# A change to a kernel

A Trainium2 kernel in raw Bass. Each change is traced through the code before it is run; then its result is given, and at the end why.

## The inputs

From the reference program:

~~~python
D_MODEL = 1024
BATCH = 1
SEQ = 128
DEPTH = 2
DEC_BATCH = 1
DEC_SEQ = 128
PAST_LEN = 128
GRID_W = 64
BR_WIDTH = 512
N_BRANCH = 3
RET_HEADS = 4
RET_DK = BR_WIDTH // RET_HEADS
RET_DV = BR_WIDTH // RET_HEADS
RET_CHUNK = 128
NA_HEADS = 4
NA_HD = BR_WIDTH // NA_HEADS
NA_ROWS = 8
NA_COLS = 16
NA_QBLOCK = 16
NA_KBLOCK = 32
CTX_QBLOCK = 128
HG_HEADS = 4
HG_DK = BR_WIDTH // HG_HEADS
HG_DV = BR_WIDTH // HG_HEADS
HG_CHUNK = 32
ROPE_BASE = 10000.0
D_FF = 2816
N_EXPERTS = 8
TOP_K = 2
N_DENSE = (DEPTH + 1) // 2
N_MOE = DEPTH // 2
N_MOD = 6
EPS = 1e-6
F_MIN = 1e-30
NEG_INF = -1e30
D_IN = 12 * BR_WIDTH + N_BRANCH * D_MODEL
SPLITS = [BR_WIDTH * i for i in range(1, 13)]
F32 = jnp.float32
kernel_name = 'hybrid_prefix_diffusion_trunk_step'
_drawn_inputs = setup_inputs
def setup_inputs(seed: int = 0) -> dict:
    key = jax.random.key(seed)
    ks = jax.random.split(key, 24)
    D, W = D_MODEL, BR_WIDTH
    def n(k, shape, s):
        return s * jax.random.normal(k, shape, F32)
    hh = jnp.arange(RET_HEADS, dtype=F32)
    gamma_logit = jnp.log1p(-(2.0 ** (-5.0 - hh))) + (5.0 + hh) * jnp.log(2.0)
    return {
        'x_prompt': n(ks[0], (BATCH, SEQ, D), 1.0),
        'x_sample': n(ks[1], (DEC_BATCH, DEC_SEQ, D), 1.0),
        'c': n(ks[2], (DEC_BATCH, D), 1.0),
        'cache_na_k': n(ks[3], (DEC_BATCH, DEPTH, PAST_LEN, NA_HEADS, NA_HD), 1.0),
        'cache_na_v': n(ks[4], (DEC_BATCH, DEPTH, PAST_LEN, NA_HEADS, NA_HD), 1.0),
        'state_ret': n(ks[5], (DEC_BATCH, DEPTH, 2, RET_HEADS, RET_DK, RET_DV), 1.0),
        'state_hgrn': n(ks[6], (DEC_BATCH, DEPTH, 2, HG_HEADS, HG_DK, HG_DV), 0.5),
        'c_ctx': n(ks[7], (D,), 1.0),
        'w_mod': n(ks[8], (DEPTH, D, N_MOD * D), 0.5 * D ** -0.5),
        'b_mod': n(ks[9], (DEPTH, N_MOD * D), 0.02),
        'norm_g': 1.0 + n(ks[10], (DEPTH, 4, D), 0.02),
        'w_in': n(ks[11], (DEPTH, D, D_IN), D ** -0.5),
        'ret_decay': gamma_logit + n(ks[12], (DEPTH, 2, RET_HEADS), 0.1),
        'na_rpb': n(ks[13], (DEPTH, NA_HEADS, 2 * NA_ROWS - 1, 2 * NA_COLS - 1), 0.1),
        'hg_lb': n(ks[14], (DEPTH, 2, HG_HEADS * HG_DK), 0.1),
        'hg_norm': 1.0 + n(ks[15], (DEPTH, HG_HEADS * HG_DV), 0.02),
        'w_br': n(ks[16], (DEPTH, N_BRANCH, W, D), W ** -0.5),
        'w_o': n(ks[17], (DEPTH, D, D), D ** -0.5),
        'w_ffn_gu': n(ks[18], (N_DENSE, D, 2 * D_FF), D ** -0.5),
        'w_ffn_down': n(ks[19], (N_DENSE, D_FF, D), D_FF ** -0.5),
        'w_router': n(ks[20], (N_MOE, D, N_EXPERTS), D ** -0.5),
        'w_exp_gu': n(ks[21], (N_MOE, N_EXPERTS, D, 2 * D_FF), D ** -0.5),
        'w_exp_down': n(ks[22], (N_MOE, N_EXPERTS, D_FF, D), D_FF ** -0.5),
    }
def setup_inputs(seed=0):
    import zlib
    import numpy as np
    out = dict(_drawn_inputs(seed))
    spreads = {}
    factors = {}
    for name, (base, spread) in spreads.items():
        noise = np.random.default_rng([zlib.crc32(name.encode()), seed]).standard_normal(out[name].shape)
        drawn = base * np.exp(spread * noise) if base else spread * noise
        out[name] = jnp.asarray(drawn.astype(out[name].dtype))
    for name, factor in factors.items():
        out[name] = (out[name] * factor).astype(out[name].dtype)
    return out
~~~

## The kernel

This version passes the check below. Parts that the changes do not touch are left out, as marked.

~~~python
from contextlib import ExitStack
import numpy as np
import concourse.bass as bass
from concourse import mybir
F32 = mybir.dt.float32
R32 = mybir.dt.float32r
I32 = mybir.dt.int32
U32 = mybir.dt.uint32
ALU = mybir.AluOpType
ACT = mybir.ActivationFunctionType
AX_X = mybir.AxisListType.X
P = 128
D = 1024
KD = D // P
W = 512
H = 4
HD = W // H
L = 2
E = 8
# ... lines 20 to 24 left out
GRID_W, NA_COLS = 64, 16
EPS, F_MIN = 1e-6, 1e-30
SLOTS = 3
SLAB = KD * 2 * FS + 2 * D
UNIT = 2048
NPART = SLAB // UNIT
NLEV = 7
CONST_W = {"ident": P, "cos": HD, "sin": HD, "above": P, "below": P, "mask_above": P, "mask_below": P,
           "ramp_up": P, "ramp_down": P, "window": P, "iota": 2 * P, "half": 2, "age": 2, "before": P, "ones": P}
# ... lines 34 to 38 left out
NCONST = _at
BR_AFTER = {13: 0, 15: 1, 17: 2}
STAGED = [0, 1, 4, 5, 7, 8, 9]
NSLAB_MOD = 12
MOD_FIRST = 4
# ... lines 44 to 50 stand in the diff
        slabs = [("mod", n // NSLAB_MOD, n % NSLAB_MOD) for n in range(L * NSLAB_MOD)]
    for j in range(NWIN):
        slabs.append(("win", l, j))
        if j in BR_AFTER:
            slabs.append(("br", l, BR_AFTER[j]))
    return slabs + [("wo", l, 0), ("skip", l, 0), ("wo", l, 1)] + [("skip", l, 1)] * (l == L - 1)
MIX_SLABS = [[key for key in layer_slabs(l) if key[0] in ("win", "br", "wo")] for l in range(L)]
MIX_UNITS = 2 * len(MIX_SLABS[0])
STEP = {key[0:1] + key[2:]: c for c, key in enumerate(MIX_SLABS[0])}
def ring_plan():
    uses, before, at, plan = [0] * SLOTS, [None] * SLOTS, 0, {}
    for l in range(L):
# ... lines 63 to 65 left out
        for key in todo:
            s = at % SLOTS
            at += 1
            if key[0] != "skip":
                plan[key] = (s, uses[s], before[s])
                uses[s] += key[0] != "ffn"
                before[s] = key
    assert at % SLOTS == 0
    return plan, before
def program(nc, x, c_t, b_mod_t, norm_t, lb_t, decay, hgn, rpb, cache_kt, cache_v, s_ret, s_hg, router, consts, levels,
            w_mod, w_in, w_br, w_o, w_ff, y, new_k, new_v, new_ret, new_hg):
    plan, before0 = ring_plan()
    per_expert = [len(range(s, NFS, SLOTS)) for s in range(SLOTS)]
    with ExitStack() as ctx:
        def sb(name, width, dt=F32):
            return ctx.enter_context(nc.sbuf_tensor(name, [P, width], dt))[:, :]
        def sem(name):
            return ctx.enter_context(nc.semaphore(name))
        def shared(whole, parts):
            with ExitStack() as first:
                a = [first.enter_context(nc.sbuf_tensor(n, [P, w], F32))[:, :] for n, w in whole]
            return a, [sb(n, w, R32) for n, w in parts]
        rings = [shared([(f"ring{s}", SLAB)], [(f"ring_lo{s}", SLAB)]) for s in range(SLOTS)]
        ring, ring_lo = [r[0][0] for r in rings], [r[1][0] for r in rings]
        x_sb = sb("x_sb", 2 * D).rearrange("p (g c) -> p g c", g=2)
        gkt = "p (g k t) -> p g k t"
        h_hi, h_lo = (sb(n, 2 * D, R32).rearrange(gkt, g=2, k=KD) for n in ("h_hi", "h_lo"))
        wide = sb("wide", 2 * D)
        xn = wide.rearrange("p (g c) -> p g c", g=2)
        stage = wide.rearrange("p (b g c) -> p b g c", b=2, g=2)
        merged = xn
        h32 = wide.rearrange(gkt, g=2, k=KD)
        (rv_hi, rg_hg), (w_hi0,) = shared([("rv_hi", 2 * W), ("rg_hg", 2 * W)], [("w_hi0", UNIT)])
        w_hi1 = sb("w_hi1", UNIT, R32)
        bt_hi, bt_lo = (v.rearrange("p (g k t) -> p g k t", g=2, k=4) for v in (w_hi1[:, 0:D], w_hi1[:, D:2 * D]))
        (nv, state_out), (w_hi2,) = shared([("nv", 2 * W), ("state_out", 2 * W)], [("w_hi2", UNIT)])
        w_hi = [w_hi0, w_hi1, w_hi2]
        m_hi = [r[:, 2 * UNIT:3 * UNIT] for r in ring_lo]
        rv_hi = rv_hi.rearrange("p (g c) -> p g c", g=2)
        rg_hg = rg_hg.rearrange("p (g c) -> p g c", g=2)
        nv = nv.rearrange("p (g c) -> p g c", g=2)
        gate = sb("gate", 2 * D)
        gates = gate.rearrange("p (g c) -> p g c", g=2)
# ... lines 109 to 115 stand in the diff
        kdec = u1[:, 2 * D:3 * D].rearrange("p (d c) -> p d c", d=2)
        ratt = u1[:, 3 * D:4 * D].rearrange(ght, g=2, h=H)
        qdec = u1[:, 4 * D:5 * D].rearrange("p (d h t) -> p d h t", d=2, h=H)
        rope = u1[:, 5 * D:6 * D].rearrange("p (b c) -> p b c", b=2)
        nqT, nkT = (u2[:, i * D:(i + 1) * D].rearrange(ght, g=2, h=H) for i in (0, 1))
        lg1 = u2[:, 2 * D:3 * D].rearrange("p (h s t) -> p h s t", h=H, s=2)
        lg0 = u2[:, 3 * D:3 * D + W].rearrange("p (h t) -> p h t", h=H)
        pT0 = u2[:, 3 * D + W:4 * D].rearrange("p (h t) -> p h t", h=H)
        pT1 = u2[:, 4 * D:5 * D].rearrange("p (s h t) -> p s h t", s=2, h=H)
        hq, f_pre, f_suf, k_f, k_b, f_sufx = (u1[:, i * D:(i + 1) * D] for i in range(6))
        b_prex, q_lev, k_lev = (u2[:, i * D:(i + 1) * D] for i in range(3))
        hatt = u2[:, 4 * D:5 * D]
        act_s = u[:, 0:2 * W].rearrange("p (t c) -> p t c", t=2)[:, :, 0:FS]
        act_v = u[:, D:2 * D].rearrange("p (b t c) -> p b t c", b=2, t=2)
        act_hi, act_lo = (v.rearrange("p (t j m) -> p t j m", t=2, j=2) for v in (act_hi, act_lo))
        e_out = u[:, 3 * D:11 * D]
        br_ = sb("br", 2 * D)
# ... lines 133 to 138 left out
        state0 = sb("state0", 2 * W).rearrange("p (d h c) -> p d h c", d=2, h=H)
        cache = sb("cache", 2 * W)
        ckT = cache[:, 0:W].rearrange("p (h t) -> p h t", h=H)
        cv = cache[:, W:2 * W]
        over_out = cache
        level_mask = sb("level_mask", 8 * P, I32).rearrange("p (v t) -> p v t", v=8)
        con = sb("con", NCONST)
        hgn_sb = sb("hgn_sb", W)
        rout_w = sb("rout_w", KD * E).rearrange("p (k e) -> p k e", k=KD)
        cond = sb("cond", KD * 2).rearrange("p (k g) -> p k g", k=KD)
# ... lines 149 to 155 stand in the diff
        lbw = sb("lbw", 6 * 8).rearrange("p (n c) -> p n c", n=6)
        lb = sb("lb", L * 8).rearrange("p (l n) -> p l n", l=L)
        olb = sb("olb", L * 8).rearrange("p (l n) -> p l n", l=L)
        dec = sb("dec", L * 8)
        lgw = sb("lgw", 2 * L * 8).rearrange("p (n c) -> p n c", n=2)
        lg = sb("lg", L * 8).rearrange("p (l d h) -> p l d h", l=L, d=2)
        kd = sb("kd", L * 8).rearrange("p (l d h) -> p l d h", l=L, d=2)
# ... lines 163 to 181 left out
        count = sb("count", E, I32)
        r1 = sb("r1", 2 * E).rearrange("p (g e) -> p g e", g=2)
        ps = ctx.enter_context(nc.psum_tensor("ps", [P, 8, 512], F32))
# ... lines 185 to 190 left out
        slab_in = [sem(f"slab_in{s}") for s in range(SLOTS)]
        part_in = [[sem(f"part{p}_in{s}") for s in range(SLOTS)] for p in range(NPART)]
# ... lines 193 to 202 left out
        cond_ready = sem("cond_ready")
# ... lines 204 to 209 left out
        declog_ready = sem("declog_ready")
        lg_ready = sem("lg_ready")
        kdx_ready = sem("kdx_ready")
        kdexp_ready = sem("kdexp_ready")
# ... lines 214 to 219 stand in the diff
        mod_rest = sem("mod_rest_ready")
        mod_ready = sem("mod_ready")
        sq_ready = sem("sq_ready")
        ms_ready = sem("ms_ready")
# ... lines 224 to 265 left out
        mix_hi = sem("mix_hi_ready")
        mix_lo = sem("mix_lo_ready")
        mix_half = sem("mix_half_used")
# ... lines 269 to 328 left out
        def released(key):
            kind, l, i = key
            return {"mod": (mod_done, NSLAB_MOD * l + i + 1), "win": (win_done, NWIN * l + i + 1),
                    "br": (pr_done, 6 * l + 2 * i + 2), "wo": (wo_done, 2 * l + i + 1),
                    "ffn": (down_done, i + 1)}[kind]
# ... lines 334 to 340 stand in the diff
        part_used = (gua_done, gu_done, down_done)
        def part_loaded(p, e, i):
            return part_in[p][i % SLOTS], e * (16 * per_expert[i % SLOTS]) + 16 * (i // SLOTS + 1)
        @block.sync
        def _(sp):
            source = {"win": w_in, "br": w_br, "wo": w_o, "ffn": w_ff}
            def load(key):
                s, _, before = plan[key]
                if before is not None and before[0] != "ffn":
                    sp.wait_ge(*released(before))
                if key[0] == "ffn":
                    if before[0] == "ffn":
                        load_parts(0, key[2], before[2] + 1)
                    else:
                        load_parts(0, key[2], None, 0, NPART - 1)
                        if key[2] == SLOTS - 1:
# ... lines 357 to 360 left out
                src = w_mod[key[1] * NSLAB_MOD + key[2]] if key[0] == "mod" else source[key[0]][key[1], key[2]]
                sp.dma_start(ring[s][:, 0:src.shape[1]], src).then_inc(slab_in[s], 16)
            def last_parts(l, n):
                sp.wait_ge(wo_done, 2 * l + 2)
                for i in range(SLOTS):
                    load_parts(n, i, None, NPART - 1, NPART)
            def load_parts(n, i, used, first=0, end=NPART):
                for p in range(first, end):
                    if used is not None:
                        sp.wait_ge(part_used[p], used)
                    part = slice(p * UNIT, (p + 1) * UNIT)
                    sp.dma_start(ring[i % SLOTS][:, part], w_ff[n, i][:, part]).then_inc(part_in[p][i % SLOTS], 16)
            for l in range(L):
                slabs = layer_slabs(l)
                if l == 0:
                    for s in range(SLOTS):
                        load(slabs[s])
                    with sp.Fori(1, MOD_TURNS) as t:
                        for s in range(SLOTS):
                            sp.wait_ge(mod_done, t * SLOTS + (s - SLOTS + 1))
                            sp.dma_start(ring[s][:, 0:KD * 512], w_mod[t * SLOTS + s]).then_inc(slab_in[s], 16)
                    slabs = slabs[MOD_TURNS * SLOTS:]
                for key in slabs:
                    if key[0] != "skip":
                        load(key)
# ... lines 386 to 388 left out
            for s in range(SLOTS):
# ... lines 390 to 392 left out
            def rest_of(e):
                for i in range(SLOTS, NFS):
                    load_parts(e + 1, i, e * NFS + (NFS + i - SLOTS + 1))
            with sp.Fori(0, E - 1) as e:
                rest_of(e)
                for s in range(SLOTS):
                    load_parts(e + 2, s, e * NFS + (NFS + max(i for i in range(NFS) if i % SLOTS == s) + 1))
            rest_of(E - 1)
            for q in (s_kout, s_vout, s_srout, s_shout):
                sp.wait_ge(q, 16 * L)
            sp.wait_ge(s_yout, 16)
        @block.gpsimd
        def _(pool):
            pool.dma_start(cond, c_t).then_inc(s_cond, 16)
# ... lines 407 to 410 left out
            def power(out, in_, done, n):
                pool.tensor_tensor(out, in_, con_("half")[:, 0:1].broadcast_to([P, n]), ALU.pow).then_inc(done, 1)
            for l in range(L):
# ... lines 414 to 453 left out
            pool.wait_ge(x_new, 2 * L)
            pool.dma_start(y, x_sb).then_inc(s_yout, 16)
        @block.scalar
        def _(act):
            A = nc.scalar.activation
            chain = [0]
            def pair(v):
                return v.rearrange("p (b c) -> p b c", b=2)
            def link(ins):
                chain[0] += 1
                ins.then_inc(act_step, 1)
# ... lines 465 to 471 stand in the diff
            act.wait_ge(decabs_ready, 1)
            link(A(lgw[:, 0, :], lgw[:, 0, :], ACT.Exp, scale=-1.0))
            A(lgw[:, 0, :], lgw[:, 0, :], ACT.Ln, bias=con_("ones")[:, 0:1]).then_inc(declog_ready, 1)
            act.wait_ge(kdx_ready, 1)
            A(kd, kd, ACT.Exp).then_inc(kdexp_ready, 1)
            def squares_x(l, n):
                if n == 0 and l == 0:
                    act.wait_ge(s_x, 16)
                else:
                    act.wait_ge(x_new, 2 * l + (n == 2))
# ... lines 482 to 491 stand in the diff
                    act.wait_ge(xt_done, w + g + 1)
                    for k in range(4, KD):
                        m = 0 if n == 0 else 3
                        ins = A(h32[:, g, k, :], ps[:, 5 + 2 * g, (k - 4) * P:(k - 3) * P], ACT.Identity,
                                scale=modc[:, m + 1, k, g:g + 1], bias=modc[:, m, k, g:g + 1])
                    ins.then_inc(ht_act, 1)
            def post_norm(l, n, src):
                for g in range(2):
                    ins = A(xn[:, g, :], src[g], ACT.Square, accum_out=ss[:, g:g + 1])
                ins.then_inc(sq_ready, 1)
                act.wait_ge(rs_ready, 4 * l + n + 1)
                for g in range(2):
                    ins = A(xn[:, g, :], src[g], ACT.Copy, scale=rs[:, g:g + 1])
                ins.then_inc(post_read, 1)
            def softmax(l, lgt, off, done, ready):
                act.wait_ge(done, l + 1)
                for h in range(H):
                    v = lgt[:, h] if off else lgt[:, h, :]
                    v = v.rearrange("p s t -> p (s t)") if off else v
                    ins = A(v, v, ACT.Exp, bias=negmax[:, off + h:off + h + 1],
                            accum_out=psums[:, off + h:off + h + 1])
                ins.then_inc(ready, 1)
            def panel(l, j):
                act.wait_ge(win_done, NWIN * l + j + 1)
                func = ACT.Copy
                if j in STAGED:
# ... lines 518 to 525 left out
                    if j == 7:
                        func = ACT.Silu
                elif j in (2, 10):
                    dst = [rv_hi[:, g, :] for g in range(2)]
                elif j in (3, 11):
# ... lines 531 to 533 left out
                    func = ACT.Silu
# ... lines 535 to 546 left out
                for g in range(2):
                    ins = A(dst[g], ps[:, 2 * (j % 2) + g, :], func)
                ins.then_inc(win_read, 1)
            def input_hi(l, n):
                for g in range(2):
                    act.wait_ge(ht_dve, 4 * l + n + g + 1)
                    act.wait_ge(ht_act, 4 * l + n + g + 1)
                    A(h_hi[:, g], h32[:, g], ACT.Copy).then_inc(h_hi_ready, 1)
            def mix_split(l, m):
                if m >= MIX_UNITS:
                    return
                key, half, b, count = mix_unit(l, m)
                s, u, _ = plan[key]
                act.wait_ge(slab_in[s], 16 * (u + 1))
                if m >= SLOTS:
# ... lines 562 to 567 stand in the diff
                A(bt_hi.rearrange("p g k t -> p g (k t)"), ps[:, bank:bank + 2, :], ACT.Copy).then_inc(brt_hi, 1)
            def split(p, e, i, count):
                act.wait_ge(*part_loaded(p, e, i))
                if count is not None:
                    act.wait_ge(part_used[p], count)
                A(w_hi[p], ring[i % SLOTS][:, p * UNIT:(p + 1) * UNIT], ACT.Copy).then_inc(hi_ready[p], 1)
            def gather_hi(e):
                act.wait_ge(gather_done, e + 1)
                for b in range(2):
                    A(h_hi[:, 0, 4 * b:4 * b + 4, :].rearrange("p k m -> p (k m)"), ps[:, 2 + b, :], ACT.Copy)\
                        .then_inc(gather_read_act, 1)
            def ffn(tiles, e, last, first=False):
                base = e * NFS
                for i in range(NFS):
# ... lines 582 to 585 left out
                    if not (i == 0 and first):
                        act.wait_ge(act_ready, base + i)
                    A(act_s[:, 0:tiles, :], ps[:, 4:4 + tiles, 0:FS], ACT.Silu).then_inc(sil_ready, 1)
# ... lines 589 to 593 left out
                    A(act_hi[:, 0:tiles].rearrange("p t j m -> p t (j m)"), ps[:, 6:6 + tiles, 0:FS], ACT.Copy)\
                        .then_inc(acth_ready, 1)
                    split(2, e, i, None if i == 0 and first else base + i)
# ... lines 597 to 602 left out
            def expert(e, last):
                base = e * NFS + NFS
                rows_out = e_out[:, bass.ds(e * D, D)].rearrange("p (b c) -> p b c", b=2)
                def read_sums():
                    act.wait_ge(down_done, base + NFS)
                    A(rows_out, ps[:, 0:2, :], ACT.Copy).then_inc(acc_read, 1)
                n = act.value_load(count[0:1, bass.ds(e, 1)])
                with act.If(n > P):
                    act.wait_ge(over_gather_done, e + 1)
                    A(h_hi[:, 1].rearrange("p (b k) m -> p b (k m)", b=2), ps[:, 4:6, :], ACT.Copy)
                    A(weighT[:, 0], ps[:, 6, 0:2 * P].rearrange("p (g m) -> p g m", g=2), ACT.Copy).then_inc(over_read_act, 1)
                    ffn(2, e + 1, last)
                    read_sums()
                    A(pair(over_out), ps[:, 2:4, :], ACT.Copy).then_inc(over_acc_read, 1)
                    if not last:
                        gather_hi(e + 1)
                with act.Else():
                    act.sem_inc(over_read_act, 1)
                    act.sem_inc(over_acc_read, 1)
                    ffn(1, e + 1, last)
# ... lines 623 to 628 stand in the diff
                for d in range(2):
                    for h in range(H):
                        A(ratt[:, d, h, :], con_(("above", "below")[d]), ACT.Exp, scale=lg[:, l, d, h:h + 1])
                        ins = A(q_dec[:, d, h, :], con_(("ramp_up", "ramp_down")[d]), ACT.Exp,
                                scale=lg[:, l, d, h:h + 1])
                ins.then_inc(exps_ready, 1)
# ... lines 635 to 645 stand in the diff
                    mix_split(l, m)
                for j in range(NWIN):
                    c = STEP["win", j]
                    mix_split(l, 2 * c + 3)
# ... lines 650 to 658 left out
                    if j == 6:
# ... lines 660 to 662 left out
                        A(state_out.rearrange("p (b c) -> p b c", b=2), ps[:, 4:6, :], ACT.Copy).then_inc(rst_read, 1)
# ... lines 664 to 667 left out
                    if j in (9, 10):
# ... lines 669 to 671 left out
                        A(dst, ps[:, 6:8, :], ACT.Sigmoid).then_inc(t_read_act, 1)
                act.wait_ge(ho_done, l + 1)
                for g in range(2):
                    for h in range(H):
                        ins = A(f_pre[:, (4 * g + h) * HD:(4 * g + h + 1) * HD], ps[:, 6 + g, h * HD:(h + 1) * HD], ACT.Square,
# ... lines 677 to 679 left out
                A(q_lev.rearrange("p (b c) -> p b c", b=2), ps[:, 4:6, :], ACT.Copy).then_inc(ks_read, 1)
                act.wait_ge(hst_done, l + 1)
                act.wait_ge(s_srout, 16 * (l + 1))
                A(state_out.rearrange("p (b c) -> p b c", b=2), ps[:, 4:6, :], ACT.Copy).then_inc(hst_read, 1)
                branch_hi(l, 2, 6)
                mix_split(l, MIX_UNITS - 3)
                for g in range(2):
                    act.wait_ge(mt_done, 2 * l + g + 1)
                    A(h_hi[:, g].rearrange("p (b k) t -> p b (k t)", b=2), ps[:, 4 + 2 * g:6 + 2 * g, :], ACT.Copy)\
                        .then_inc(mt_hi, 1)
                mix_split(l, MIX_UNITS - 2)
                mix_split(l, MIX_UNITS - 1)
# ... lines 692 to 706 left out
                else:
                    act.wait_ge(rdiff_ready, 1)
                    A(rw[:, :, 1:2], rw[:, :, 1:2], ACT.Exp).then_inc(rexp_ready, 1)
# ... lines 710 to 715 left out
                    for e in range(E):
                        act.wait_ge(weigh_done, e + 1)
                        A(weighT[:, e % 2], ps[:, 4 + e % 2, 0:2 * P].rearrange("p (g m) -> p g m", g=2), ACT.Copy)\
                            .then_inc(weigh_read, 1)
                    act.wait_ge(y_ready, 1)
                    post_norm(l, 3, [ff_y[:, g, :] for g in range(2)])
# ... lines 722 to 739 stand in the diff
                for c in range(4):
                    ins = nc.tensor.transpose(ps[:, 2 + part, c * height:(c + 1) * height],
                                              mod_rows[0:height, part, c * P:(c + 1) * P], ident[0:height, 0:height])
                ins.then_inc(mod_turned, 1)
            def turn_rows(l, n):
                w = 4 * l + 2 * (n == 2)
                for g in range(2):
                    pe.wait_ge(xn_ready, w + g + 1)
                    for k in range(KD):
# ... lines 749 to 751 left out
            def product(out, a_hi, a_lo, b_hi, b_lo, start, stop):
                mm(out, a_hi, b_lo, start=start, stop=False, skip_group_check=True)
                mm(out, a_lo, b_hi, start=False, stop=False, skip_group_check=True)
                return mm(out, a_hi, b_hi, start=False, stop=stop, skip_group_check=True)
            def unit(l, step, half, blocks):
                key, half, b, count = mix_unit(l, 2 * step + half)
                pe.wait_ge(mix_lo, count + 1)
# ... lines 759 to 764 stand in the diff
                if j >= 14:
                    pe.wait_ge(pr_read, 6 * l + j - 13)
                if j == 0:
                    pe.wait_ge(h_hi_ready, input_count(l, 0, 1))
# ... lines 769 to 771 left out
                for half in range(2):
                    hi, lo = unit(l, STEP["win", j], half, 4)
                    for g in range(2):
                        for k in range(4):
                            ins = product(ps[:, 2 * (j % 2) + g, :], h_hi[:, g, 4 * half + k, :], h_lo[:, g, 4 * half + k, :],
                                          hi[:, k, :], lo[:, k, :], half == 0 and k == 0, half == 1 and k == 3)
                    ins.then_inc((mix_half, win_done)[half], 1)
# ... lines 779 to 797 left out
            def level(l, v):
# ... lines 799 to 804 left out
                for u in range(8):
                    ins = mm(ps[:, 6 + u // 4, (u % 4) * P:(u % 4 + 1) * P], k_lev[:, u * P:(u + 1) * P],
                             q[:, u * P:(u + 1) * P], start=True, stop=True)
                ins.then_inc(lev_done, 1)
            def project(l, n):
# ... lines 810 to 812 left out
                for part in range(2):
                    hi, lo = unit(l, STEP["br", n], part, 2)
                    for half in range(2):
                        cols = slice(half * 512, (half + 1) * 512)
                        for g in range(2):
                            for k in range(2):
                                ins = product(ps[:, 2 * half + g, :], bt_hi[:, g, 2 * part + k, :], bt_lo[:, g, 2 * part + k, :],
                                              hi[:, k, cols], lo[:, k, cols], part == 0 and k == 0, part == 1 and k == 1)
                        if part == 1:
                            ins.then_inc(pr_done, 1)
                    if part == 0:
                        ins.then_inc(mix_half, 1)
            def turn_merged(l):
                pe.wait_ge(merged_ready, l + 1)
                pe.wait_ge(hst_read, l + 1)
                for g in range(2):
                    for k in range(KD):
# ... lines 830 to 832 left out
            def output(l):
# ... lines 834 to 836 left out
                for half in range(2):
                    for part in range(2):
                        hi, lo = unit(l, STEP["wo", half], part, 4)
# ... lines 840 to 843 left out
                        ins.then_inc((mix_half, wo_done)[part], 1)
# ... lines 845 to 933 left out
            def pieces(l, j):
# ... lines 935 to 963 left out
                if j == 7:
# ... lines 965 to 967 left out
                    for s, keys in ((0, nkT[:, 1]), (1, ckT)):
                        for h in range(H):
                            ins = mm(ps[:, 4 + s, h * P:(h + 1) * P], nqT[:, 1, h, :], keys[:, h, :], start=True, stop=True)
                    ins.then_inc(na1_done, 1)
                if j == 8:
                    pe.wait_ge(na1_read, l + 1)
                    for h in range(H):
                        ins = mm(ps[:, 4, h * P:(h + 1) * P], nqT[:, 0, h, :], nkT[:, 0, h, :], start=True, stop=True)
# ... lines 976 to 989 left out
                if j == 11:
                    pe.wait_ge(pt0_read, l + 1)
                    for h in range(H):
                        hc = slice(h * HD, (h + 1) * HD)
                        mm(ps[:, 4, hc], pT0[:, h, :], nv[:, 0, hc], start=True, stop=True)
                    for h in range(H):
                        hc = slice(h * HD, (h + 1) * HD)
                        mm(ps[:, 5, hc], pT1[:, 0, h, :], nv[:, 1, hc], start=True, stop=False)
                        ins = mm(ps[:, 5, hc], pT1[:, 1, h, :], cv[:, hc], start=False, stop=True)
# ... lines 999 to 1014 left out
            def recurrence_out(l):
# ... lines 1016 to 1018 left out
                for g in range(2):
                    for h in range(H):
                        hc = slice(h * HD, (h + 1) * HD)
                        u = 4 * g + h
                        ins = mm(ps[:, 6 + g, hc], hatt[:, u * P:(u + 1) * P], rv_hi[:, g, hc], start=True, stop=(g == 0))
                        if g:
                            mm(ps[:, 7, hc], q_lev[:, hc], state0[:, 0, h, :], start=False, stop=False)
                            ins = mm(ps[:, 7, hc], q_lev[:, W + h * HD:W + (h + 1) * HD], state0[:, 1, h, :],
# ... lines 1027 to 1029 left out
                for d in range(2):
                    for h in range(H):
                        a = d * W + h * HD
# ... lines 1033 to 1035 left out
                for d in range(2):
                    for h in range(H):
                        hc = slice(h * HD, (h + 1) * HD)
                        ins = mm(ps[:, 4 + d, hc], q_lev[:, d * W + h * HD:d * W + (h + 1) * HD], rv_hi[:, 0, hc],
                                 start=True, stop=True)
# ... lines 1041 to 1050 stand in the diff
                    turn_rows(l, 0)
                for j in range(NWIN):
                    panel(l, j)
                    pieces(l, j)
                    if j in BR_AFTER:
# ... lines 1056 to 1068 left out
                else:
                    for g in range(2):
                        for k in range(KD):
                            ins = mm(ps[:, 0, g * E:(g + 1) * E], h32[:, g, k, :], rout_w[:, k, :], start=(k == 0), stop=(k == KD - 1))
                    ins.then_inc(rlog_done, 1)
                    for g in range(2):
                        for k in range(KD):
# ... lines 1076 to 1078 left out
                    mm(ps[:, 0, 0:E], con_("before"), sel[:, 0, :], start=True, stop=True)
                    mm(ps[:, 0, E:2 * E], con_("before"), sel[:, 1, :], start=True, stop=False)
                    mm(ps[:, 0, E:2 * E], con_("ones"), sel[:, 0, :], start=False, stop=True)
                    for g in range(2):
                        ins = mm(ps[:, 0, 2 * E:3 * E], con_("ones"), sel[:, g, :], start=(g == 0), stop=(g == 1))
# ... lines 1084 to 1091 left out
                    for e in range(E + 1):
# ... lines 1093 to 1099 left out
                        if e:
                            pe.wait_ge(weigh_read, e)
                            for g in range(2):
                                for half in range(2):
                                    a = (e - 1) * D + half * 512
                                    ins = mm(ps[:, 2 * g + half, :], weighT[:, (e - 1) % 2, g, :], e_out[:, a:a + 512],
                                             start=(e == 1), stop=(e == E), skip_group_check=True)
# ... lines 1107 to 1109 left out
        def _(dve):
            V = nc.vector
            chain = [0]
            def link(ins):
                chain[0] += 1
                ins.then_inc(dve_step, 1)
                dve.wait_ge(dve_step, chain[0])
# ... lines 1117 to 1123 stand in the diff
            V.tensor_tensor(lbw[:, 2, :], lbr[:, 1, :], lbw[:, 0, :], ALU.subtract).then_inc(lbsub_ready, 1)
            dve.wait_ge(lbexp_ready, 1)
            link(V.tensor_tensor(lbw[:, 3, :], lbw[:, 1, :], lbw[:, 2, :], ALU.add))
            link(V.reciprocal(lbw[:, 4, :], lbw[:, 3, :]))
            link(V.tensor_tensor(lbw[:, 1:3, :], lbw[:, 1:3, :], lbw[:, 4, :].unsqueeze(1).broadcast_to([P, 2, 8]), ALU.mult))
            V.tensor_tensor(lb[:, 0, :], lbw[:, 1, :], lbw[:, 1, :], ALU.subtract)
            link(V.tensor_tensor(lbw[:, 5, :], lbw[:, 1, :], lbw[:, 2, :], ALU.add))
            link(V.tensor_tensor(lb[:, 1, :], lbw[:, 5, :], lbw[:, 1, :], ALU.subtract))
# ... lines 1132 to 1135 left out
            own(V.scalar_tensor_tensor(lgf, dec, 0.0, lgw[:, 0, :], ALU.min, ALU.subtract), lg_ready, 1)
# ... lines 1137 to 1141 left out
            def mean_square(l, n):
                dve.wait_ge(sq_ready, 4 * l + n + 1)
                V.tensor_scalar(ms, ss[:, 0:2], 1.0 / D, EPS, ALU.mult, ALU.add).then_inc(ms_ready, 1)
# ... lines 1145 to 1157 left out
            def read_mod(part):
                slabs = MOD_GROUPS[part]
                dve.wait_ge(mod_turned, part + 1)
                return V.tensor_copy(mod_raw[:, 8 * slabs[0]:8 * slabs[-1] + 8].rearrange("p (n c g) -> p n c g", c=4, g=2),
                                     ps[:, 2 + part, 0:8 * len(slabs)].rearrange("p (c n g) -> p n c g", c=4, g=2))
            def modulation(l, first, end, raw, done, value):
                blocks = slice(first * KD, end * KD)
                link(V.tensor_tensor(modc.rearrange("p m k g -> p (m k) g")[:, blocks], raw.rearrange("p (n g) -> p n g", g=2),
                                     bm[:, l, blocks].unsqueeze(2).broadcast_to([P, (end - first) * KD, 2]), ALU.add))
                for m, n in ((1, 0), (4, 2)):
                    if first <= m < end:
                        ins = V.scalar_tensor_tensor(modc[:, m], modc[:, m], 1.0,
                                                     ng[:, l, n, :].unsqueeze(2).broadcast_to([P, KD, 2]), ALU.add, ALU.mult)
                for m, n in ((2, 1), (5, 3)):
                    if first <= m < end:
                        ins = V.tensor_tensor(modc[:, m], modc[:, m], ng[:, l, n, :].unsqueeze(2).broadcast_to([P, KD, 2]), ALU.mult)
                own(ins, done, value)
            def rotate(l, q):
# ... lines 1176 to 1188 left out
                link(ins)
# ... lines 1190 to 1279 left out
            def heads_turned(l, n, bank):
                dve.wait_ge(brt_hi, 3 * l + n + 1)
                V.tensor_tensor(bt_lo.rearrange("p g k t -> p g (k t)"), ps[:, bank:bank + 2, :],
                                bt_hi.bitcast(F32).rearrange("p g k t -> p g (k t)"), ALU.subtract).then_inc(brt_read, 1)
            def input_lo(l, n):
                for g in range(2):
                    dve.wait_ge(h_hi_ready, input_count(l, n, g))
                    V.tensor_tensor(h_lo[:, g], h32[:, g], h_hi.bitcast(F32)[:, g], ALU.subtract).then_inc(h_lo_ready, 1)
            def mix_split(l, m):
                key, half, b, count = mix_unit(l, m)
                s = plan[key][0]
                dve.wait_ge(mix_hi, count + 1)
                part = slice(half * UNIT, (half + 1) * UNIT)
                V.tensor_tensor(ring_lo[s][:, part], ring[s][:, part], m_hi[b].bitcast(F32), ALU.subtract).then_inc(mix_lo, 1)
# ... lines 1294 to 1296 left out
            def gated(l, n):
# ... lines 1298 to 1300 left out
                for half in range(2):
                    dve.wait_ge(pr_done, 6 * l + 2 * n + half + 1)
# ... lines 1303 to 1313 left out
            def recurrence_keys(l):
# ... lines 1315 to 1318 left out
                V.tensor_tensor(k_lev[:, W:2 * W], k_b[:, 0:W], b_prex[:, 0:W], ALU.mult).then_inc(qk_end, 1)
# ... lines 1320 to 1339 left out
            def split(p, i, count):
                dve.wait_ge(hi_ready[p], count + 1)
                part = slice(p * UNIT, (p + 1) * UNIT)
# ... lines 1343 to 1355 left out
            def ffn(tiles, base, last, next_tokens=None):
                for i in range(NFS):
# ... lines 1358 to 1368 left out
                    V.tensor_tensor(act_lo[:, 0:tiles].rearrange("p t j m -> p t (j m)"), ps[:, 6:6 + tiles, 0:FS],
                                    act_hi.bitcast(F32)[:, 0:tiles].rearrange("p t j m -> p t (j m)"), ALU.subtract)\
                        .then_inc(actT_ready, 1)
                    split(2, i, base + i)
            def routing():
                dve.wait_ge(rlog_done, 1)
                own(V.tensor_copy(rl.rearrange("p g e -> p (g e)"), ps[:, 0, 0:2 * E]), rcopy_ready, 1)
                for g in range(2):
                    ins = V.max(rmax[:, g, :], rl[:, g, :])
                link(ins)
                for g in range(2):
                    ins = V.max_index(ridx[:, g, :], rmax[:, g, :], rl[:, g, :])
                V.tensor_tensor(rw[:, :, 1:2], rmax[:, :, 1:2], rmax[:, :, 0:1], ALU.subtract).then_inc(rdiff_ready, 1)
                dve.wait_ge(rdiff_ready, 1)
                link(V.tensor_copy(rif, ridx))
# ... lines 1384 to 1387 left out
                link(ins)
                own(V.tensor_tensor(sel, sel, r1, ALU.add), sel_ready, 1)
# ... lines 1390 to 1392 left out
                link(V.tensor_scalar(rw[:, :, 2:3], rw[:, :, 1:2], 1.0, None, ALU.add))
                link(V.reciprocal(rw[:, :, 3:4], rw[:, :, 2:3]))
                link(V.tensor_tensor(rw[:, :, 4:5], rw[:, :, 1:2], rw[:, :, 3:4], ALU.mult))
# ... lines 1396 to 1398 left out
                link(ins)
                V.tensor_tensor(rgate, rgate, r1, ALU.add)
                dve.wait_ge(place_done, 1)
                link(V.scalar_tensor_tensor(place, ps[:, 0, 0:2 * E].rearrange("p (g e) -> p g e", g=2), 1.0, sel,
                                            ALU.add, ALU.mult))
                V.tensor_scalar(place, place, -1.0, None, ALU.add)
                own(V.tensor_copy(count, ps[:, 0, 2 * E:3 * E]), place_ready, 1)
            def expert(e, base, last):
# ... lines 1407 to 1409 left out
                n = dve.value_load(count[0:1, one])
                with dve.If(n > P):
# ... lines 1412 to 1417 left out
                    V.tensor_tensor(h_lo[:, 1].rearrange("p (b k) m -> p b (k m)", b=2), ps[:, 4:6, :],
                                    h_hi.bitcast(F32)[:, 1].rearrange("p (b k) m -> p b (k m)", b=2), ALU.subtract)\
# ... lines 1420 to 1427 left out
                with dve.Else():
                    dve.sem_inc(over_pick_ready, 1)
                    dve.sem_inc(over_read_dve, 1)
                    dve.sem_inc(over_sum_read, 1)
# ... lines 1432 to 1437 stand in the diff
                link(ins)
                V.tensor_tensor(decays, ratt[:, 0], ratt[:, 1], ALU.add)
                dve.wait_ge(s_bias, 16 * (l + 1))
                link(V.tensor_tensor(bias, bias, con_("window").unsqueeze(1).broadcast_to([P, H, P]), ALU.add))
                if l:
                    mix_split(l, 0)
                rows(l, 0)
# ... lines 1445 to 1456 stand in the diff
                for m in range(1, SLOTS):
                    mix_split(l, m)
                ahead(l, "win", 0)
                rotate(l, 0)
                ahead(l, "win", 1)
                turned(l, 0, pair(u1[:, 0:D]))
                rotate(l, 1)
                ahead(l, "win", 2)
                turned(l, 1, pair(u1[:, D:2 * D]))
# ... lines 1466 to 1471 left out
                turned(l, 2, pair(u2[:, 0:D]))
                ahead(l, "win", 6)
                turned(l, 3, pair(u2[:, D:2 * D]))
# ... lines 1475 to 1521 left out
                mix_split(l, MIX_UNITS - 3)
# ... lines 1523 to 1600 left out
def _constants(rows):
# ... lines 1602 to 1609 left out
    first = np.clip(q - NA_COLS // 2, 0, GRID_W - NA_COLS)[:, None]
# ... lines 1611 to 1645 left out
~~~

## The check

Each version is built for the chip and then run in the instruction-level simulator with its race detector on. The run must end, and the outputs must be finite and agree with the reference within bounds. A version can fail by a data race, a semaphore race, a deadlock, NaN or inf, wrong values, a read of memory that it has not written, or a refusal by the build. The simulator fills memory that was never written with NaN and refuses most reads of bytes that still belong to an earlier tile.

## Change 1, to the kernel above

~~~diff
--- before.py
+++ after.py
@@ -44,7 +44,10 @@
 MOD_TURNS = L * NSLAB_MOD // SLOTS
 MOD_SPLIT = -(-MOD_FIRST // SLOTS) * SLOTS
 MOD_GROUPS = [range(0, MOD_SPLIT), range(MOD_SPLIT, L * NSLAB_MOD)]
-COND_PAD = 2 * max(len(r) for r in MOD_GROUPS) - 2
+MOD_CUTS = (2 * MOD_SPLIT + SLOTS, 2 * MOD_SPLIT + 6, 2 * MOD_SPLIT + 12, 2 * MOD_SPLIT + 24)
+MOD_UNITS = 2 * L * NSLAB_MOD
+COND_PAD = P - 2
+COND_W = 2 * COND_PAD + 2
 def layer_slabs(l):
     slabs = []
     if l == 0:
@@ -109,7 +112,8 @@
         q_dec = gate[:, 0:2 * W].rearrange("p (d h t) -> p d h t", d=2, h=H)
         decays = gate[:, 2 * W:3 * W].rearrange("p (h t) -> p h t", h=H)
         bias = gate[:, 3 * W:4 * W].rearrange("p (h t) -> p h t", h=H)
-        (u,), (_, act_hi, act_lo, _) = shared([("u", 11 * D)], [("u_head", 2 * D), ("act_hi", W), ("act_lo", W), ("u_tail", 8 * D)])
+        (u,), (_, act_hi, act_lo, u_tail) = shared([("u", 11 * D)], [("u_head", 2 * D), ("act_hi", W), ("act_lo", W), ("u_tail", 8 * D)])
+        cond_hi, cond_lo = (u_tail[:, a * D:a * D + KD * COND_W].rearrange("p (k c) -> p k c", k=KD) for a in (1, 3))
         u1, u2 = u[:, 0:6 * D], u[:, 6 * D:11 * D]
         ght = "p (g h t) -> p g h t"
         rqT, rkT = (u1[:, i * D:(i + 1) * D].rearrange(ght, g=2, h=H) for i in (0, 1))
@@ -149,7 +153,6 @@
         bm = sb("bm", L * NMOD).rearrange("p (l n) -> p l n", l=L)
         ng = sb("ng", L * 4 * KD).rearrange("p (l n k) -> p l n k", l=L, n=4)
         modc = sb("modc", NMOD * 2).rearrange("p (m k g) -> p m k g", m=6, k=KD)
-        cond_pad = sb("cond_pad", KD * (2 * COND_PAD + 2)).rearrange("p (k c) -> p k c", k=KD)
         mod_rows = sb("mod_rows", 2 * 512).rearrange("p (b c) -> p b c", b=2)
         mod_raw = sb("mod_raw", L * NMOD * 2)
         lbr = sb("lbr", L * 8).rearrange("p (l n) -> p l n", l=L)
@@ -214,6 +217,7 @@
         kd_ready = sem("kd_ready")
         mod_done = sem("mod_slab_done")
         pad_ready = sem("cond_pad_zero")
+        cond_lo_ready = sem("cond_lo_ready")
         mod_copied = sem("mod_rows_copied")
         mod_turned = sem("mod_rows_turned")
         mod_read = sem("mod_read")
@@ -334,7 +338,13 @@
         def input_count(l, n, g):
             return 4 * l + n + g + 1
         def mix_unit(l, m):
-            return MIX_SLABS[l][m // 2], m % 2, (MIX_UNITS * l + m) % SLOTS, MIX_UNITS * l + m
+            count = MOD_UNITS + MIX_UNITS * l + m
+            return MIX_SLABS[l][m // 2], m % 2, count % SLOTS, count
+        def mod_unit(m):
+            n = m // 2
+            return ("mod", n // NSLAB_MOD, n % NSLAB_MOD), m % 2, m % SLOTS, m
+        def mod_used(m):
+            return (mod_done if m % 2 else mix_half), m // 2 + 1
         def mix_used(l, m):
             key, half, _, count = mix_unit(l, m)
             return released(key) if half else (mix_half, count // 2 + 1)
@@ -465,7 +475,23 @@
                 act.wait_ge(act_step, chain[0])
             act.wait_ge(s_cond, 16)
             act.wait_ge(pad_ready, 1)
-            A(cond_pad[:, :, COND_PAD:COND_PAD + 2], cond, ACT.Silu).then_inc(cond_ready, 1)
+            link(A(cond, cond, ACT.Silu))
+            A(cond_hi[:, :, COND_PAD:COND_PAD + 2], cond, ACT.Copy).then_inc(cond_ready, 1)
+            def mod_split(first, end):
+                for m in range(first, end):
+                    (_, l, i), half, b, _ = mod_unit(m)
+                    s, u, _ = plan[("mod", l, i)]
+                    act.wait_ge(slab_in[s], 16 * (u + 1))
+                    if m >= SLOTS:
+                        act.wait_ge(*mod_used(m - SLOTS))
+                    A(m_hi[b], ring[s][:, half * UNIT:(half + 1) * UNIT], ACT.Copy).then_inc(mix_hi, 1)
+            def copy_mod(part):
+                slabs = MOD_GROUPS[part]
+                act.wait_ge(mod_done, slabs[-1] + 1)
+                A(mod_rows[0:2 * len(slabs), part, :], ps[0:2 * len(slabs), part, :], ACT.Copy).then_inc(mod_copied, 1)
+            mod_split(0, MOD_CUTS[0])
+            copy_mod(0)
+            mod_split(MOD_CUTS[0], MOD_CUTS[1])
             act.wait_ge(s_const, 16 * 7)
             act.wait_ge(lbsub_ready, 1)
             A(lbw[:, 1:3, :], lbw[:, 1:3, :], ACT.Exp).then_inc(lbexp_ready, 1)
@@ -482,10 +508,6 @@
                 for g in range(2):
                     ins = A(xn[:, g, :], x_sb[:, g, :], ACT.Square, accum_out=ss[:, g:g + 1])
                 ins.then_inc(sq_ready, 1)
-            def copy_mod(part):
-                slabs = MOD_GROUPS[part]
-                act.wait_ge(mod_done, slabs[-1] + 1)
-                A(mod_rows[0:2 * len(slabs), part, :], ps[0:2 * len(slabs), part, :], ACT.Copy).then_inc(mod_copied, 1)
             def turn_read(l, n):
                 w = 4 * l + 2 * (n == 2)
                 for g in range(2):
@@ -562,6 +584,8 @@
                     act.wait_ge(*mix_used(l, m - SLOTS))
                 elif l:
                     act.wait_ge(down_done, NFS)
+                else:
+                    act.wait_ge(*mod_used(MOD_UNITS - SLOTS + m))
                 A(m_hi[b], ring[s][:, half * UNIT:(half + 1) * UNIT], ACT.Copy).then_inc(mix_hi, 1)
             def branch_hi(l, n, bank):
                 act.wait_ge(brt_done, 3 * l + n + 1)
@@ -623,6 +647,8 @@
                     read_sums()
             for l in range(L):
                 squares_x(l, 0)
+                if l == 0:
+                    mod_split(MOD_CUTS[1], MOD_CUTS[2])
                 act.wait_ge(lg_ready, 1)
                 if l:
                     act.wait_ge(pr_read, 6 * l)
@@ -635,11 +661,12 @@
                 if l:
                     mix_split(l, 0)
                 else:
-                    copy_mod(0)
+                    mod_split(MOD_CUTS[2], MOD_CUTS[3])
                 act.wait_ge(mod_ready, l + 1)
                 turn_read(l, 0)
                 input_hi(l, 0)
                 if l == 0:
+                    mod_split(MOD_CUTS[3], MOD_UNITS)
                     mix_split(0, 0)
                     copy_mod(1)
                 for m in range(1, SLOTS):
@@ -722,18 +749,6 @@
         @block.tensor
         def _(pe):
             mm = nc.tensor.matmul
-            def modulate(part):
-                slabs = MOD_GROUPS[part]
-                height = 2 * len(slabs)
-                for i, n in enumerate(slabs):
-                    s, u, _ = plan[("mod", n // NSLAB_MOD, n % NSLAB_MOD)]
-                    pe.wait_ge(slab_in[s], 16 * (u + 1))
-                    w = ring[s][:, 0:KD * 512].rearrange("p (k c) -> p k c", k=KD)
-                    at = COND_PAD - 2 * i
-                    for k in range(KD):
-                        ins = mm(ps[0:height, part, :], cond_pad[:, k, at:at + height], w[:, k, :],
-                                 start=(i == 0 and k == 0), stop=(n == slabs[-1] and k == KD - 1), skip_group_check=True)
-                    ins.then_inc(mod_done, 1)
             def turn_mod(part):
                 height = 2 * len(MOD_GROUPS[part])
                 pe.wait_ge(mod_copied, part + 1)
@@ -759,6 +774,21 @@
                 pe.wait_ge(mix_hi, count + 1)
                 lo = ring_lo[plan[key][0]][:, half * UNIT:(half + 1) * UNIT]
                 return [v.rearrange("p (k c) -> p k c", k=blocks) for v in (m_hi[b], lo)]
+            def modulate(part, first, end):
+                slabs = MOD_GROUPS[part]
+                for n in range(first, end):
+                    at = COND_PAD - 2 * (n - slabs[0])
+                    for half in range(2):
+                        key, half, b, count = mod_unit(2 * n + half)
+                        pe.wait_ge(mix_lo, count + 1)
+                        pe.wait_ge(mix_hi, count + 1)
+                        hi, lo = (v.rearrange("p (k c) -> p k c", k=4)
+                                  for v in (m_hi[b], ring_lo[plan[key][0]][:, half * UNIT:(half + 1) * UNIT]))
+                        for k in range(4):
+                            ins = product(ps[:, part, :], cond_hi[:, 4 * half + k, at:at + P], cond_lo[:, 4 * half + k, at:at + P],
+                                          hi[:, k, :], lo[:, k, :], n == slabs[0] and half == 0 and k == 0,
+                                          n == slabs[-1] and half == 1 and k == 3)
+                        ins.then_inc((mix_half, mod_done)[half], 1)
             def panel(l, j):
                 if j >= 2:
                     pe.wait_ge(win_read, NWIN * l + j - 1)
@@ -1041,10 +1071,13 @@
                 ins.then_inc(hst_done, 1)
                 turn_heads(l, 2, br[:, 0], 6)
             pe.wait_ge(cond_ready, 1)
-            modulate(0)
+            pe.wait_ge(cond_lo_ready, 1)
+            modulate(0, 0, MOD_SPLIT)
+            modulate(1, MOD_SPLIT, MOD_SPLIT + 4)
+            turn_mod(0)
+            modulate(1, MOD_SPLIT + 4, MOD_SPLIT + 9)
             turn_rows(0, 0)
-            turn_mod(0)
-            modulate(1)
+            modulate(1, MOD_SPLIT + 9, L * NSLAB_MOD)
             turn_mod(1)
             for l in range(L):
                 if l:
@@ -1117,7 +1150,18 @@
             def own(ins, s, value):
                 ins.then_inc(s, 1)
                 dve.wait_ge(s, value)
-            V.memset(cond_pad, 0.0).then_inc(pad_ready, 1)
+            own(V.memset(u[:, 4 * D:8 * D], 0.0), pad_ready, 1)
+            dve.wait_ge(cond_ready, 1)
+            pair_at = slice(COND_PAD, COND_PAD + 2)
+            V.tensor_tensor(cond_lo[:, :, pair_at], cond, cond_hi.bitcast(F32)[:, :, pair_at], ALU.subtract).then_inc(cond_lo_ready, 1)
+            def mod_split(first, end):
+                for m in range(first, end):
+                    key, half, b, count = mod_unit(m)
+                    s = plan[key][0]
+                    dve.wait_ge(mix_hi, count + 1)
+                    part = slice(half * UNIT, (half + 1) * UNIT)
+                    V.tensor_tensor(ring_lo[s][:, part], ring[s][:, part], m_hi[b].bitcast(F32), ALU.subtract).then_inc(mix_lo, 1)
+            mod_split(0, MOD_CUTS[1])
             dve.wait_ge(s_const, 16 * 7)
             link(V.tensor_tensor(lbw[:, 0, :], lbr[:, 0, :], lbr[:, 1, :], ALU.max))
             V.tensor_tensor(lbw[:, 1, :], lbr[:, 0, :], lbw[:, 0, :], ALU.subtract)
@@ -1432,6 +1476,8 @@
                     ffn(1, base, last, None if last else lambda: gather_lo(e + 1))
             for l in range(L):
                 mean_square(l, 0)
+                if l == 0:
+                    mod_split(MOD_CUTS[1], MOD_CUTS[2])
                 dve.wait_ge(exps_ready, l + 1)
                 for d, name in ((0, "mask_above"), (1, "mask_below")):
                     ins = V.tensor_tensor(ratt[:, d], ratt[:, d], con_(name).unsqueeze(1).broadcast_to([P, H, P]), ALU.mult)
@@ -1445,12 +1491,14 @@
                 if l == 0:
                     link(read_mod(0))
                     modulation(0, 0, 2, mod_raw[:, 0:8 * MOD_FIRST], mod_ready, 1)
+                    mod_split(MOD_CUTS[2], MOD_CUTS[3])
                 else:
                     dve.wait_ge(mod_read, 1)
                     modulation(1, 0, 6, mod_raw[:, 2 * NMOD:4 * NMOD], mod_ready, 2)
                 turn_read(l, 0)
                 input_lo(l, 0)
                 if l == 0:
+                    mod_split(MOD_CUTS[3], MOD_UNITS)
                     mix_split(0, 0)
                     own(read_mod(1), mod_read, 1)
                     modulation(0, 2, 6, mod_raw[:, 8 * MOD_FIRST:2 * NMOD], mod_rest, 1)
~~~

### Trace

1. Hunks in order.
- Constants: `MOD_CUTS`, `MOD_UNITS`, `COND_PAD = P - 2`, `COND_W`.
- Buffers: `cond_hi`, `cond_lo` become R32 views of `u_tail`; `cond_pad` goes.
- New semaphore `cond_lo_ready`.
- `mix_unit` counts shift by `MOD_UNITS`; `mod_unit` and `mod_used` are added.
- ACT: Silu in place, hi copy, `mod_split`, `copy_mod` moved, further split calls, and an `else` wait in `mix_split`.
- PE: `modulate` becomes three fp32r products per block over `ps[:, part, :]`, reordered around `turn_mod` and `turn_rows`.
- DVE: memset of `u[:, 4 * D:8 * D]`, low parts, `mod_split` calls.

2. Numbers. `MOD_TURNS` = 24/3 = 8 and `MOD_SPLIT` = 6, so the groups are slabs 0–5 and 6–23. `MOD_CUTS` = (15, 18, 24, 36), `MOD_UNITS` = 48, `COND_PAD` = 126, `COND_W` = 254. The removed buffer is KD*70 floats wide and only one semaphore is added, so SBUF use falls.

3. Do the views match the memset? `u_head` (2D), `act_hi` and `act_lo` (W each) put `u_tail` at 3D of `u`. With a = 1, `cond_hi` covers u 4D to 4D+2032. With a = 3, `cond_lo` covers 6D to 6D+2032. 8*254 = 2032 fits 2D, so the views do not overlap and both lie in the zeroed 4D:8D. Column 126 holds the pair. Slab i of a group reads columns 126-2i to 254-2i, giving rows 2i and 2i+1: i = 0 reads 126:254, the exact end; i = 17 reads 92:220. In bounds.

4. Who writes these bytes, and in what order? DVE: `own(V.memset(...), pad_ready, 1)`. ACT waits for `pad_ready`, runs Silu under `link`, which waits for completion, then copies to `cond_hi` with `cond_ready`. DVE waits for `cond_ready` and writes the pair of `cond_lo`. PE waits for both semaphores. The zeros precede PE through the chain `pad_ready` to `cond_ready`. The pads are written as F32 through `u` and read as float32r through `u_tail`; zero has the same value in either form. The Trainium skill does not say whether a builder tracks rounding by address; the kernel's rings already use such paired names, though they rewrite the bytes as R32. A small doubt remains.

5. Does anyone overwrite u 4D:8D while PE still reads it? `ratt` is 3D:4D, outside. `qdec` (4D), `rope` (5D), `nqT` (6D) and `nkT` (7D) belong to the panel pieces. The first of these steps, `rotate(l, 0)`, follows `ahead(l, "win", 0)`; its own wait lines are left out. Its input comes from panel 0's product, which PE issues after `turn_mod(1)`, and MATMULs complete in program order as the Trainium skill's TensorE page states. `ratt`'s early exponentials do not touch the views. No overlap is printed.

6. Is the split data guarded? `m_hi[b]` is `ring_lo[b]` columns 4096:6144, past the 4096 columns of a mod slab. Unit 0: ACT waits for `slab_in[0]` at 16, copies columns 0:2048, `mix_hi` 1. DVE waits for 1 and writes the low part in place, `mix_lo` 1. PE waits for both. Unit 3 (slab 1, half 1, b = 0) waits `mod_used(0)` = `mix_half` 1. Unit 4 waits `mod_used(1)` = `mod_done` 1. The last, unit 47, waits `mod_used(44)` = `mix_half` 23, which is unit 44's increment. SP reloads a slot on `t * SLOTS + (s - SLOTS + 1)`: t = 1, s = 0 is `mod_done` 1, now posted by slab 0's second half, after both halves.

7. Do the shifted counts still agree? 48 is divisible by 3 and even, so `count % SLOTS` and parity are unchanged. PE has posted `mix_half` 24 times before layer 0; unit 0 of layer 0 has count 48, so its use is `mix_half` 25, the first panel increment. For l = 0, m = 0, 1, 2 the `else` waits `mod_used(45..47)` = `mod_done` 23, `mix_half` 24, `mod_done` 24. Those units used b = 0, 1, 2. Agrees. All `mix_half` increments come from PE.

8. Does the early order deadlock? ACT splits 0–14; unit 14 needs `mod_used(11)`, that is `mod_done` 6. DVE's `mod_split(0, 18)` follows without waiting for anything else. PE finishes slab 5; ACT runs `copy_mod(0)` (wait 6), then 15–17. DVE goes on to the `lb` and decay work, which answers ACT's `lbsub_ready`, `decabs_ready` and `kdx_ready`. PE waits at unit 18 (slab 9). ACT then does `squares_x` and 18–23; DVE does `mean_square` on `sq_ready` and 18–23. PE runs 18 and 19, then `turn_mod(0)`, whose `mod_copied` is already 1, then 20–23. ACT's unit 23 waits `mix_half` 11, from unit 20. No cycle.

9. Middle part. PE stops at unit 24. ACT does the exponentials (`exps_ready`), then starts 24–35. DVE passes `exps_ready`, calls `rows(l, 0)`, then `read_mod(0)` on `mod_turned` 1, already posted, then 24–35. PE runs 24–29 and `turn_rows(0, 0)`, waiting for `xn_ready` from `rows`, earlier on DVE. ACT's unit 35 waits for `mod_used(32)` = `mix_half` 17; unit 32 is slab 16, after `turn_rows`, and its split precedes it on both engines. The inner lines of `rows` are left out; nothing printed makes it wait on later PE work.

10. Tail. ACT and DVE do `turn_read`, `input_hi` and `input_lo`, needing only `xt_done`, `mod_ready` and each other. Both then split 36–47 and unit 0 of the mixer. ACT's `copy_mod(1)` waits for `mod_done` 24, and PE's `turn_mod(1)` for `mod_copied` 2. DVE's `read_mod(1)` follows. Win slab 0 loads after `mod_done` 22. Each wait has an earlier supplier.

11. PSUM collisions? Part 0 accumulates in bank 0 and part 1 in bank 1; turned rows go to banks 2 and 3, and `turn_rows` feeds reads such as `ps[:, 5 + 2 * g` in the upper banks. ACT reads bank 0 in `copy_mod(0)` while PE writes bank 1. Bank 1 is read after all its matmuls; panel 0 writes banks 0 and 1 only after `turn_mod(1)`, which waited for that copy. Panel 1 writes banks 2 and 3 and needs `mix_lo` of unit 2, which DVE posts after `own(read_mod(1), mod_read, 1)`. Closed.

12. Does the open group in bank 1 survive the interleaving? `first_mm` clears only the bank it writes, by the Trainium skill's PSUM page; the transposes go to other banks. The start flag falls once, at the group's first slab, half 0, k = 0. All 128 rows are written each time, zeros off the pair.

13. Values: the three-term product drops only low times low, like the other projections here. Blocks 0–3 and 4–7 meet k = 4*half + k of `cond`. Operands are 128x128 by 128x512 as in the panels, and `at` is even.

14. Forecast. No fault follows. The riskiest access is the reuse of `m_hi` and the rings across the mod-to-mixer seam, closed by `act.wait_ge(*mod_used(MOD_UNITS - SLOTS + m))`. The remaining doubt is the F32-zeroed padding read as float32r, and the left-out lines. A pass is expected.

Verdict before the run: it passes the check (chance of passing: 77 in 100).

### Result

The version read memory that it had not written, or went out of bounds.

~~~text
RuntimeError: Attempt to read data for sbuf tensor u_tail (id: 28) accessed memory that's potentially conflicting with
  - u (line 89, 
~~~

## Trying a fix

The message, cut after `line 89, `, says that a read of `u_tail` met bytes that conflict with `u`. The two names share addresses, since `u_tail` starts at 3D of `u`. The new line `own(V.memset(u[:, 4 * D:8 * D], 0.0), pad_ready, 1)` writes the padding through `u`. Afterwards only columns 126 and 127 of each block are rewritten through `cond_hi` and `cond_lo`. Every window `at:at + P` in `modulate` also takes padding columns, whose last writer is still `u`. Step 4 raised this as a doubt about rounding and let it pass because zero has the same value. The repair here writes the padding through `u_tail`, as R32, before `pad_ready`. That one line serves both views; the rings' low parts are already rewritten through `ring_lo`, so they need no such mend.

~~~diff
--- before.py
+++ after.py
@@ -1151,5 +1151,6 @@
                 ins.then_inc(s, 1)
                 dve.wait_ge(s, value)
-            own(V.memset(u[:, 4 * D:8 * D], 0.0), pad_ready, 1)
+            link(V.memset(u[:, 4 * D:8 * D], 0.0))
+            own(V.tensor_tensor(u_tail[:, D:5 * D], u[:, 4 * D:8 * D], u[:, 4 * D:8 * D], ALU.subtract), pad_ready, 1)
             dve.wait_ge(cond_ready, 1)
             pair_at = slice(COND_PAD, COND_PAD + 2)
~~~

`link` completes the memset, then the subtraction writes zeros over the same bytes through `u_tail`: `u_tail[:, D:5 * D]` is `u` 4D to 8D. The R32 output of an in-place `tensor_tensor` follows the form used for `ring_lo`. `pad_ready` still reaches 1 once, and `dve_step` takes one more count that `link` itself tracks. No space is added. The risk left is a second fault in the left-out lines, chiefly a later writer of `u` 4D:8D. Chance of passing: 80 in 100.

The patched version passed the check.

The pass shows that writing the padding under `u_tail` is enough, and the rest of the change then holds in the simulator; the patched version was not run on a chip. The subtraction puts zeros over zeros in the same bytes, so the products get the same values as before: the patch meets the ownership rule and only quiets the check. It gives up no part of the change, and adds one vector instruction before `pad_ready`.

## Why change 1 failed

The rule, from the check's text, is that most reads must not meet bytes that still belong to another tensor, whatever they hold. Before the change, `cond_pad` was a tensor of its own, cleared and read under one name.

Only the checker objects, as far as the code settles it: the `pad_ready` chain orders the clear before the reads, and zero bits are the same in both dtypes. A chip was not run.

The trace in hindsight. Step 4 went wrong. It accepted the pads on equal bit patterns and kept only a small doubt, framed as a question of rounding in the builder. The rule at stake was ownership, and the check's own text states it: the simulator "refuses most reads of bytes that still belong to an earlier tile".

Step 4 also excused the pads by the rings' paired names, while noting that the rings rewrite their bytes. That difference was the evidence: `ring_lo` and `m_hi` are written under their own names over the whole read range, and the pads were not. Comparing the write at `COND_PAD:COND_PAD + 2` with the read at `at:at + P` would have shown 126 of slab 0's 128 columns unwritten under `u_tail`.

Step 14 was wrong in "No fault follows" and in naming the `m_hi` and ring seam as the riskiest access; it repeated the doubt about the padding but gave it little weight. Step 3's offsets are right, yet they prove only that the bytes are zero. The patched version leaves those offsets alone and changes the name of the last write.

To carry over. When a change places an operand in a second tensor overlaid on the same bytes, check that every column read under the new name was written under that name; a clear through the old name does not count for most reads in this simulator, even if the bytes and the order are right.
